# A change to a kernel

A Trainium2 kernel in raw Bass. Each change is traced through the code before it is run; then its result is given, and at the end why.

## The inputs

From the reference program:

~~~python
D_MODEL = 1024
BATCH = 1
SEQ = 256
DEPTH = 1
HEAD_DIM = 64
N_HEADS_SB = 8
N_HEADS_MOBA = 8
D_SB = N_HEADS_SB * HEAD_DIM
D_MOBA = N_HEADS_MOBA * HEAD_DIM
SB_Q_BLOCK = 128
MOBA_BLOCK = 256
MOBA_TOPK = 3
MOBA_Q_CHUNK = 16
REL_BUCKETS = 32
REL_MAX_DIST = 128
N_EXPERTS = 32
TOP_K = 4
D_EXPERT = D_MODEL
SWIGLU_LIMIT = 7.0
SWIGLU_ALPHA = 1.702
RMS_EPS = 1e-6
IN_SPLIT_POINTS = (D_SB, 2 * D_SB, 3 * D_SB, 3 * D_SB + D_MOBA, 3 * D_SB + 2 * D_MOBA, 3 * D_SB + 3 * D_MOBA, 3 * D_SB + 3 * D_MOBA + D_MODEL)
D_IN_PROJ = 3 * D_SB + 3 * D_MOBA + 2 * D_MODEL
kernel_name = "hybrid_stickbreak_moba_moe_block"
_gather_blocks = jax.vmap(jax.vmap(lambda blk, idx: blk[idx]))
_drawn_inputs = setup_inputs
def setup_inputs(seed: int = 0) -> dict:
    key = jax.random.key(seed)
    ks = jax.random.split(key, 15)
    f32 = jnp.float32
    nrm = lambda k, shape, s: jax.random.normal(k, shape, f32) * s
    return {
        "x": nrm(ks[0], (BATCH, SEQ, D_MODEL), 1.0),
        "norm_mix_g": 1.0 + nrm(ks[1], (DEPTH, D_MODEL), 0.02),
        "w_in": nrm(ks[2], (DEPTH, D_MODEL, D_IN_PROJ), D_MODEL ** -0.5),
        "w_proj_sb": nrm(ks[3], (DEPTH, D_SB, D_MODEL), D_SB ** -0.5),
        "w_proj_moba": nrm(ks[4], (DEPTH, D_MOBA, D_MODEL), D_MOBA ** -0.5),
        "w_out": nrm(ks[5], (DEPTH, D_MODEL, D_MODEL), D_MODEL ** -0.5),
        "rel_bias": nrm(ks[6], (REL_BUCKETS, N_HEADS_MOBA), 0.5),
        "norm_ffn_g": 1.0 + nrm(ks[7], (DEPTH, D_MODEL), 0.02),
        "w_router": nrm(ks[8], (DEPTH, D_MODEL, N_EXPERTS), D_MODEL ** -0.5),
        "b_router": nrm(ks[9], (DEPTH, N_EXPERTS), 0.01),
        "w_gate_up": nrm(ks[10], (DEPTH, N_EXPERTS, D_MODEL, 2 * D_EXPERT), D_MODEL ** -0.5),
        "b_gate_up": nrm(ks[11], (DEPTH, N_EXPERTS, 2 * D_EXPERT), 0.02),
        "w_down": nrm(ks[12], (DEPTH, N_EXPERTS, D_EXPERT, D_MODEL), D_EXPERT ** -0.5),
        "b_down": nrm(ks[13], (DEPTH, N_EXPERTS, D_MODEL), 0.02),
        "norm_final_g": 1.0 + nrm(ks[14], (D_MODEL,), 0.02),
    }
def setup_inputs(seed=0):
    import zlib
    import numpy as np
    out = dict(_drawn_inputs(seed))
    spreads = {}
    factors = {'b_gate_up': 5.383, 'b_down': 6.134, 'norm_final_g': 2.876}
    for name, (base, spread) in spreads.items():
        noise = np.random.default_rng([zlib.crc32(name.encode()), seed]).standard_normal(out[name].shape)
        drawn = base * np.exp(spread * noise) if base else spread * noise
        out[name] = __import__('jax').numpy.asarray(drawn.astype(out[name].dtype))
    for name, factor in factors.items():
        out[name] = (out[name] * factor).astype(out[name].dtype)
    return out
~~~

## The kernel

This version passes the check below. Parts that the changes do not touch are left out, as marked.

~~~python
from contextlib import ExitStack
import numpy as np
import concourse.bass as bass
from concourse import mybir
ALU = mybir.AluOpType
ACT = mybir.ActivationFunctionType
F32 = mybir.dt.float32
BF16 = mybir.dt.bfloat16
I32 = mybir.dt.int32
U32 = mybir.dt.uint32
AX_X = mybir.AxisListType.X
P = 128
HEAD_DIM = 64
REL_MAX_DIST = 128
TOP_K = 4
SWIGLU_LIMIT = 7.0
SWIGLU_ALPHA = 1.702
RMS_EPS = 1e-6
MASKED = -1.0e30
SLOTS = 64
def bucket_rows(buckets, width):
    dist = np.arange(width) - (P - 1)
# ... lines 23 to 29 left out
def hybrid_layer(nc, x, norm_mix_g, w_in, w_proj_sb, w_proj_moba, w_out, rel_bias, norm_ffn_g,
                 w_router, b_router, w_gate_up, b_gate_up, w_down, b_down, norm_final_g,
                 bucket_onehot, out):
    D = x.shape[2]
    T = x.shape[1]
    NT = T // P
    KD = D // P
    HSB = w_proj_sb.shape[1] // HEAD_DIM
    HMB = w_proj_moba.shape[1] // HEAD_DIM
    NH = HSB + HMB
    HALF = D // 2
    E = w_router.shape[2]
    BUCKETS = rel_bias.shape[0]
    UW = bucket_onehot.shape[1]
    SCALE = HEAD_DIM ** -0.5
    RING = 12
    SLOT = 2 * D
    CH = 512
    NCH = w_in.shape[2] // CH
    TRI = 3 * P
    assert NT == 2 and KD == 8 and HSB == 8 and HMB == 8 and NCH == 10 and E == 32 and CH == HALF
    Q_SB, K_SB, V_SB, Q_MB, K_MB, V_MB = range(6)
    units = [("T", Q_SB, j) for j in range(4)] + [("T", K_SB, j) for j in range(4)]
    units += [("N", V_SB, t) for t in range(NT)]
    lead = len(units)
    first_fill = [("T", Q_MB, j) for j in range(4)] + [("T", K_MB, j) for j in range(4)]
    first_fill += [("N", c, t) for c in range(6, NCH) for t in range(NT)]
    second_fill = {3: ("N", V_MB, 0), 6: ("N", V_MB, 1)}
    fill_at, second_at = {}, {}
    for s in range(NH):
        fill_at[s] = len(units)
        units.append(first_fill[s])
        if s in second_fill:
            second_at[s] = len(units)
            units.append(second_fill[s])
    unit_no = {u: n for n, u in enumerate(units)}
    NU = len(units)
    PLACE = {c: c % 6 for c in range(NCH)}
    LAST_UNIT = {c: max(n for n, u in enumerate(units) if u[1] == c) for c in range(NCH)}
    ctx = ExitStack()
    with ctx:
        def sb(name, shape, dt=F32):
            return ctx.enter_context(nc.sbuf_tensor(name, shape, dt))
        def sem(name):
            return ctx.enter_context(nc.semaphore(name))
        bank = [ctx.enter_context(nc.psum_tensor(f"bank{i}", [P, 512], F32)) for i in range(8)]
        ring = sb("ring", [P, RING, SLOT])
        resid = sb("resid", [P, NT, D])
        scaled = sb("scaled", [P, NT, D])
        colsT = sb("colsT", [P, KD, T])
        qkT = sb("qkT", [P, 16, T])
        values = sb("values", [P, NT, D])
        gates = sb("gates", [P, NT, 2 * D])
        bias = sb("bias", [P, HMB, T])
        yT = sb("yT", [P, NH // 2, T])
        att_a = sb("att_a", [P, 2, TRI])
        att_e = sb("att_e", [P, 2, TRI])
        att_s = sb("att_s", [P, 2, TRI])
        att_w = sb("att_w", [P, 2, TRI])
        gfin = sb("gfin", [P, D])
        bgu = sb("bgu", [3 * E, 2 * D], BF16)
# ... lines 91 to 96 left out
        ident = sb("ident", [P, P])
        neg_tri = sb("neg_tri", [P, P])
        neg_one = sb("neg_one", [P, P])
        before = sb("before", [P, P], BF16)
# ... lines 101 to 108 left out
        mx = sb("mx", [P, 2, 2])
        nmx = sb("nmx", [P, 2, 2])
        rs = sb("rs", [P, 2, 2])
        rr = sb("rr", [P, 2, 2])
# ... lines 113 to 143 left out
        u_dram = nc.dram_tensor("u_scratch", (HMB, UW), F32, kind="Internal").ap()
# ... lines 145 to 164 left out
        u_ps = sem("u_ps")
        u_rd = sem("u_rd")
# ... lines 167 to 176 left out
        unit_rd = sem("unit_rd")
        z_ps = sem("z_ps")
        ln_rd = sem("ln_rd")
        softplus = sem("softplus")
        keep_rd = sem("keep_rd")
        mid_ps = sem("mid_ps")
        weight_raw = sem("weight_raw")
        weights_rd = sem("weights_rd")
        probT_rd = sem("probT_rd")
        score_rd = sem("score_rd")
        prob_raw = sem("prob_raw")
        prob_rd = sem("prob_rd")
        pv_ps = sem("pv_ps")
        pv_rd = sem("pv_rd")
# ... lines 191 to 222 left out
        dve_step = sem("dve_step")
        act_step = sem("act_step")
# ... lines 225 to 279 left out
            def experts(e0, done):
                with sp.Fori(e0, E) as e:
                    for s in range(RING):
                        sp.wait_ge(slot_used, (e + done) * RING + (s + 1 - RING))
                        load_slot(e, s)
# ... lines 285 to 292 left out
        def _(pool):
            steps = [0]
            def link(ins):
                steps[0] += 1
                ins.then_inc(pool_step, 1)
                pool.wait_ge(pool_step, steps[0])
            link(nc.gpsimd.memset(ident[:, :], 0.0))
            nc.gpsimd.affine_select(out=ident[:, :], in_=ident[:, :], compare_op=ALU.not_equal, fill=1.0, base=0,
                                    pattern=[[-1, P]], channel_multiplier=1).then_inc(consts, 1)
            nc.gpsimd.memset(neg_one[:, :], -1.0).then_inc(consts, 1)
            link(nc.gpsimd.memset(neg_tri[:, :], -1.0))
            nc.gpsimd.affine_select(out=neg_tri[:, :], in_=neg_tri[:, :], compare_op=ALU.is_ge, fill=0.0, base=0,
# ... lines 305 to 309 left out
            nc.gpsimd.iota(slot_no[:, :, :], pattern=[[0, 2 * NT], [1, SLOTS]], base=0, channel_multiplier=0,
                           allow_small_or_imprecise_dtypes=True).then_inc(consts2, 1)
            nc.gpsimd.iota(eno[:, :], pattern=[[1, E]], base=0, channel_multiplier=0,
                           allow_small_or_imprecise_dtypes=True).then_inc(consts2, 1)
            link(nc.gpsimd.memset(expert_row[:, :], 0.0))
            for a in range(3):
# ... lines 316 to 319 left out
            link(ins)
            pool.wait_ge(u_rd, 1)
            pool.dma_start(u_dram, u_sb[:, :]).then_inc(u_out, 16)
            pool.wait_ge(u_out, 16)
            pool.dma_start(bias[:, :, :], bass.AP(tensor=u_dram.tensor, offset=0, ap=[[1, P], [UW, HMB], [1, T]])
                          ).then_inc(bias_in, 16)
            def diagonal(t):
                return t.rearrange("p (b c) -> p b c", b=3)[:, 0:3:2, :]
            def mask(t, ready):
                nc.gpsimd.affine_select(out=diagonal(t), in_=diagonal(t), compare_op=ALU.is_gt, fill=0.0, base=0,
                                        pattern=[[0, 2], [1, P]], channel_multiplier=-1).then_inc(ready, 1)
            for s in range(HSB + 1):
                if s < HSB:
                    pool.wait_ge(softplus, s + 1)
                    mask(att_s[:, s % 2, :], keep_rd)
                if s >= 1:
                    pool.wait_ge(weight_raw, s)
                    mask(att_w[:, (s - 1) % 2, :], weights_rd)
            def experts(done, r):
                base = 0 if r is None else r * (E + 1)
                with pool.Fori(0, E) as e:
                    pool.wait_ge(gathered, e + (base + 1))
                    nc.gpsimd.tensor_copy(expert_sel[:, :], expert_row[:, bass.ds(e, 1)].to_broadcast([3 * E, SLOTS])
                                          ).then_inc(sel_rd, 1)
            experts(0, None)
            more_passes(pool, lambda r: experts(r * E, r))
        @block.scalar
        def _(act):
            steps = [0]
            def link(ins):
                steps[0] += 1
                ins.then_inc(act_step, 1)
                act.wait_ge(act_step, steps[0])
            def columns(n, first_bank, g0):
                for k in (2, 3, 6, 7):
                    act.wait_ge(trans_ps, n * KD + 2 * (k // 2) + 2)
                    src = bank[first_bank + k // 2][:, (k % 2) * T:(k % 2) * T + T]
                    scale = 1.0 if g0 is None else gcol[:, g0 + k:g0 + k + 1]
                    nc.scalar.activation(colsT[:, k, :], src, ACT.Copy, scale=scale).then_inc(cols_act, 1)
            def squares(t, col):
                nc.scalar.activation(scaled[:, t, :], resid[:, t, :], ACT.Square,
                                     accum_out=stat[:, col + t:col + t + 1]).then_inc(ssq, 1)
            act.wait_ge(consts, 1)
            nc.scalar.activation(stat[:, 59:60], ident[:, 0:1], ACT.Sqrt)
# ... lines 364 to 374 left out
            act.dma_start(gfin[:, :], norm_final_g.rearrange("(o d) -> o d", o=1).to_broadcast([P, D])
                          ).then_inc(late_in, 16)
            def evacuate(u):
                kind, c, j = units[u]
                act.wait_ge(unit_ps, u + 1)
                src = bank[u % 2]
                if kind == "T":
                    row = {Q_SB: 0, K_SB: 4, Q_MB: 8, K_MB: 12}[c] + j
                    dst, src = qkT[:, row, :], src[:, 0:T]
                    scale = SCALE if c in (Q_SB, Q_MB) else 1.0
                elif c in (V_SB, V_MB):
                    dst, src, scale = values[:, j, (c == V_MB) * CH:(c == V_MB) * CH + CH], src[:, :], 1.0
                else:
                    if c == 6 and j == 0:
                        act.wait_ge(piece_d, 1)
                    dst, src, scale = gates[:, j, (c - 6) * CH:(c - 5) * CH], src[:, :], 1.0
                nc.scalar.activation(dst, src, ACT.Copy, scale=scale).then_inc(unit_rd, 1)
            for u in range(lead):
                evacuate(u)
            for s in range(NH + 1):
                if s < HSB:
                    act.wait_ge(z_ps, s + 1)
                    link(nc.scalar.activation(att_a[:, s % 2, :], bank[2 + s % 3][:, 0:TRI], ACT.Abs))
                    if s == 0:
                        act.wait_ge(u_out, 16)
                    if s >= 2:
                        act.wait_ge(softplus, s - 1)
                    link(nc.scalar.activation(att_e[:, s % 2, :], att_a[:, s % 2, :], ACT.Exp, scale=-1.0))
                    nc.scalar.activation(att_e[:, s % 2, :], att_e[:, s % 2, :], ACT.Ln, bias=1.0).then_inc(ln_rd, 1)
                elif s < NH:
                    b = s % 2
                    act.wait_ge(score_rd, s - HSB + 1)
                    for q, (c0, c1) in enumerate(((0, P), (P, TRI))):
                        nc.scalar.activation(att_s[:, b, c0:c1], att_s[:, b, c0:c1], ACT.Exp, bias=nmx[:, b, q:q + 1],
                                             accum_out=rs[:, b, q:q + 1]).then_inc(prob_raw, 1)
                if s < NH:
                    evacuate(fill_at[s])
                h = s - 1
                if h >= 0:
                    act.wait_ge(mid_ps, h + 1)
                    if h >= 2:
                        act.wait_ge(pv_ps, h - 1)
                    if h < HSB:
                        nc.scalar.activation(att_w[:, h % 2, :], bank[2 + h % 3][:, 0:TRI], ACT.Exp
                                             ).then_inc(weight_raw, 1)
                    else:
                        nc.scalar.activation(att_w[:, h % 2, :], bank[6][:, 0:TRI], ACT.Copy).then_inc(probT_rd, 1)
                if s in second_at:
                    evacuate(second_at[s])
            act.wait_ge(unit_rd, NU)
            for t in range(NT):
                nc.scalar.activation(gates[:, t, :], gates[:, t, :], ACT.Sigmoid).then_inc(sigm_rd, 1)
            act.wait_ge(pv_ps, NH)
            act.dma_start(bdown_sb, b_down[0]).then_inc(late_in, 16)
            columns(1, 4, None)
            nc.scalar.activation(stat[:, 58:59], stat[:, 6:7], ACT.Sqrt)
            for t in range(NT):
                act.wait_ge(hres_rd, 2 * (t + 1))
                act.wait_ge(trans_ps, 2 * KD)
                squares(t, 8)
            act.wait_ge(rms_var, 2)
            nc.scalar.activation(stat[:, 12:14], stat[:, 10:12], ACT.Sqrt).then_inc(rms_std, 1)
            nc.scalar.activation(stat[:, 57:58], stat[:, 6:7], ACT.Exp)
            columns(2, 4, KD)
            nc.scalar.activation(pieces[0], scaled[:, :, :], ACT.Copy).then_inc(piece_rd, 1)
            act.wait_ge(logit_ps, 1)
            act.wait_ge(late_in, 16 * 7)
            nc.scalar.activation(logitT, bank[0][0:E, 0:T], ACT.Identity, bias=b_rout[:, 0:1]).then_inc(logit_rd, 1)
            act.wait_ge(piece_d, 2)
            nc.scalar.activation(pieces[1], res2, ACT.Copy).then_inc(piece_rd, 1)
            act.wait_ge(top_rd, 1)
            for t in range(NT):
                nc.scalar.activation(topp[:, t, 0:TOP_K], top[:, t, 0:TOP_K], ACT.Exp, bias=stat[:, 16 + t:17 + t],
                                     accum_out=stat[:, 18 + t:19 + t]).then_inc(pexp, 1)
            act.wait_ge(gateT_ps, 1)
            nc.scalar.activation(gateT, bank[1][0:E, 0:T], ACT.Copy).then_inc(gateT_rd, 1)
            act.wait_ge(piece_d, 3)
            nc.scalar.activation(pieces[2], res2, ACT.Copy).then_inc(piece_rd, 1)
            def experts(done):
                with act.Fori(0, E) as e:
                    nc.scalar.activation(stat[:, 61:62], stat[:, 6:7], ACT.Sigmoid)
                    act.wait_ge(gT_ps, e + (done + 1))
                    nc.scalar.activation(scatter_w[:, :, :], bank[6][:, 0:T].rearrange("p (t s) -> p t s", t=NT),
                                         ACT.Copy).then_inc(gT_rd, 1)
                    act.wait_ge(gate_rd, e + (done + 1))
                    nc.scalar.activation(sig_t, gate_t, ACT.Sigmoid, scale=SWIGLU_ALPHA).then_inc(sig_rd, 1)
                    act.wait_ge(hT_ps, e + (done + 1))
                    nc.scalar.activation(hT[:, :, :], bank[6][:, :].rearrange("p (c s) -> p c s", c=4), ACT.Copy
                                         ).then_inc(hT_rd, 1)
                    act.wait_ge(slot_used, (e + (done + 1)) * RING)
                    nc.scalar.activation(y_t, bank[6][:, :], ACT.Copy).then_inc(y_rd, 1)
            experts(0)
            more_passes(act, lambda r: experts(r * E))
# ... lines 468 to 474 left out
        def _(dve):
            steps = [0]
            V = nc.vector
            def link(ins):
                steps[0] += 1
                ins.then_inc(dve_step, 1)
                dve.wait_ge(dve_step, steps[0])
            def variance(col, n):
                dve.wait_ge(ssq, 2 * n)
# ... lines 484 to 491 left out
            def columns(n, first_bank, g0):
                for k in (0, 1, 4, 5):
                    dve.wait_ge(trans_ps, n * KD + 2 * (k // 2) + 2)
                    src = bank[first_bank + k // 2][:, (k % 2) * T:(k % 2) * T + T]
                    if g0 is None:
                        V.tensor_copy(colsT[:, k, :], src).then_inc(cols_rd, 1)
                    else:
                        V.tensor_scalar(colsT[:, k, :], src, gcol[:, g0 + k:g0 + k + 1], None, ALU.mult
                                        ).then_inc(cols_rd, 1)
# ... lines 501 to 507 left out
            link(V.tensor_copy(u_sb[:, :], bank[7][0:HMB, 0:UW]))
            V.memset(u_sb[:, 0:P - 1], MASKED).then_inc(u_rd, 1)
            dve.wait_ge(late_in, 16 * 6)
            whole, rest = gates[0:3 * E, 0, :], gates[0:3 * E, 1, :]
            link(V.tensor_copy(bgu[:, :], whole))
            link(V.tensor_tensor(rest, whole, bgu[:, :], ALU.subtract))
            link(V.tensor_copy(bgu[E:2 * E, :], gates[E:2 * E, 1, :]))
            link(V.tensor_copy(bgu[2 * E:3 * E, :], gates[2 * E:3 * E, 1, :]))
            link(V.tensor_tensor(gates[2 * E:3 * E, 0, :], gates[2 * E:3 * E, 1, :], bgu[2 * E:3 * E, :],
                                 ALU.subtract))
            V.tensor_copy(bgu[2 * E:3 * E, :], gates[2 * E:3 * E, 0, :]).then_inc(piece_d, 1)
            dve.wait_ge(bias_in, 16)
            for s in range(NH + 2):
                b = s % 2
                if s < HSB:
                    z = bank[2 + s % 3][:, 0:TRI]
                    dve.wait_ge(z_ps, s + 1)
                    dve.wait_ge(ln_rd, s + 1)
                    if s >= 2:
                        dve.wait_ge(mid_ps, s - 1)
                    V.scalar_tensor_tensor(out=att_s[:, b, :], in0=z, scalar=0.0, in1=att_e[:, b, :], op0=ALU.max,
                                           op1=ALU.add).then_inc(softplus, 1)
                elif s < NH:
                    h = s - HSB
                    z = bank[2 + s % 3]
                    dve.wait_ge(z_ps, s + 1)
                    dve.wait_ge(mid_ps, s - 1)
                    V.tensor_tensor(att_s[:, b, 0:P], z[:, 0:P], bias[:, h, P - 1::-1], ALU.add)
                    link(V.tensor_tensor(att_s[:, b, P:TRI], z[:, P:TRI], bias[:, h, ::-1], ALU.add))
                    V.reduce_max(mx[:, b, 0:1], att_s[:, b, 0:P], AX_X)
                    link(V.reduce_max(mx[:, b, 1:2], att_s[:, b, P:TRI], AX_X))
                    V.tensor_scalar(nmx[:, b, :], mx[:, b, :], -1.0, None, ALU.mult).then_inc(score_rd, 1)
                    dve.wait_ge(prob_raw, 2 * (h + 1))
                    link(V.reciprocal(rr[:, b, :], rs[:, b, :]))
                    for q, (c0, c1) in enumerate(((0, P), (P, TRI))):
                        V.tensor_scalar(att_s[:, b, c0:c1], att_s[:, b, c0:c1], rr[:, b, q:q + 1], None, ALU.mult
                                        ).then_inc(prob_rd, 1)
                h = s - 2
                if h >= 1 and h % 2 == 1:
                    pair = h // 2
                    dve.wait_ge(pv_ps, h + 1)
                    V.tensor_copy(yT[:, pair, :], bank[5 + 2 * (pair % 2)][:, 0:T]).then_inc(pv_rd, 1)
            dve.wait_ge(sigm_rd, NT)
            for m in range(2):
                for t in range(NT):
                    for c in range(2):
                        n = 4 * m + 2 * t + c
                        dve.wait_ge(out_ps, n + 1)
                        g = gates[:, t, m * D + c * CH:m * D + (c + 1) * CH]
                        link(V.tensor_tensor(g, g, bank[n % 4][:, :], ALU.mult))
                        if m == 0:
                            V.tensor_copy(stat[:, 60:61], stat[:, 6:7]).then_inc(merged, 1)
                        else:
                            V.tensor_tensor(scaled[:, t, c * CH:(c + 1) * CH], gates[:, t, c * CH:(c + 1) * CH], g,
                                            ALU.add).then_inc(merged, 1)
            columns(1, 4, None)
            for t in range(NT):
                for c in range(2):
                    dve.wait_ge(out_ps, 8 + 2 * t + c + 1)
                    part = resid[:, t, c * CH:(c + 1) * CH]
                    V.tensor_tensor(part, part, bank[2 * t + c][:, :], ALU.add).then_inc(hres_rd, 1)
            variance(8, 2)
            scale_rows(8)
# ... lines 571 to 595 left out
            link(V.tensor_tensor(chosen, chosen,
                                 topp[:, :, 0:TOP_K].rearrange("p t (j o) -> p t j o", o=1).to_broadcast(by_choice),
                                 ALU.mult))
            V.reduce_sum(gate_w[:, :, :], chosen.rearrange("p t j e -> p t e j"), AX_X).then_inc(weighted, 1)
            dve.wait_ge(weighted, 1)
            link(V.memset(gate_p[:, :, :], 0.0))
# ... lines 602 to 617 left out
            def experts(done, r):
                base = 0 if r is None else r * (E + 1)
                passes = 0 if r is None else r
                if r is not None:
                    dve.wait_ge(scattered, r)
                    V.tensor_scalar(slot_no[:, :, :], slot_no[:, :, :], float(SLOTS), None, ALU.add
                                    ).then_inc(pass_base, 1)
                    dve.wait_ge(pass_base, r)
                V.memset(y_t, 0.0).then_inc(y_rd, 1)
                V.memset(scatter_w[:, :, :], 0.0).then_inc(gT_rd, 1)
                one_hots(0).then_inc(onehot_rd, 1)
                dve.wait_ge(gathered, base + 1)
                take(bank[7][:, :]).then_inc(xe_rd, 1)
                with dve.Fori(0, E) as e:
                    dve.wait_ge(gathered, e + (base + 1))
                    one_hots(e + 1).then_inc(onehot_rd, 1)
                    V.tensor_tensor(onehot_w[:, :, :], slot_no[:, :, :],
                                    rank[:, :, bass.ds(e, 1)].to_broadcast([P, NT, P]), ALU.is_equal
                                    ).then_inc(pass_step, 1)
                    dve.wait_ge(pass_step, e * 3 + (done * 3 + 1))
                    dve.wait_ge(gT_rd, e + (base + 1))
                    V.tensor_tensor(onehot_g[:, :, :], onehot_w[:, :, :],
                                    gate_p[:, :, bass.ds(e, 1)].to_broadcast([P, NT, P]), ALU.mult
                                    ).then_inc(weighted_rd, 1)
                    dve.wait_ge(slot_used, (e + done) * RING + KD)
                    V.tensor_scalar(gate_t, bank[4][:, :], SWIGLU_LIMIT, None, ALU.min).then_inc(gate_rd, 1)
                    V.tensor_scalar(up_t, bank[5][:, :], SWIGLU_LIMIT, -SWIGLU_LIMIT, ALU.min, ALU.max
                                    ).then_inc(pass_step, 1)
                    dve.wait_ge(sig_rd, e + (done + 1))
                    V.tensor_tensor(sig_t, sig_t, gate_t, ALU.mult).then_inc(pass_step, 1)
                    dve.wait_ge(pass_step, e * 3 + (done * 3 + 3))
                    V.scalar_tensor_tensor(out=h_t, in0=up_t, scalar=1.0, in1=sig_t, op0=ALU.add, op1=ALU.mult
                                           ).then_inc(h_rd, 1)
                    dve.wait_ge(gathered, e + (base + 2))
                    take(bank[7][:, :]).then_inc(xe_rd, 1)
                dve.wait_ge(scattered, passes + 1)
                V.tensor_copy(stat[:, 62:63], stat[:, 6:7])
# ... lines 655 to 662 left out
            for t in range(NT):
                V.scalar_tensor_tensor(out=scaled[:, t, :], in0=resid[:, t, :], scalar=stat[:, 26 + t:27 + t],
                                       in1=gfin[:, :], op0=ALU.mult, op1=ALU.mult).then_inc(out_rd, 1)
        @block.tensor
        def _(pe):
# ... lines 668 to 670 left out
            pe.wait_ge(small_in, 64)
            tp(bank[6][:, 0:2 * KD], grow[:, :], ident[0:2 * KD, 0:2 * KD]).then_inc(gcol_ps, 1)
            mm(bank[7][0:HMB, 0:UW], rel_sb[:, :], hot_sb[:, :], start=True, stop=True).then_inc(u_ps, 1)
            def transposes(first_bank):
                for k in range(KD):
# ... lines 676 to 681 left out
            def column(n, k):
                pe.wait_ge(cols_act if (k // 2) % 2 else cols_rd, 4 * n + 2 * (k // 4) + k % 2 + 1)
            def unit(u):
                kind, c, j = units[u]
                pe.wait_ge(chunk_in[c], 16)
                if u >= 2:
                    pe.wait_ge(unit_rd, u - 1)
                w = chunk_w(c)
                for k in range(KD):
                    if u == 0:
                        column(0, k)
                    if kind == "T":
                        ins = mm(bank[u % 2][:, 0:T], w[:, k, j * P:(j + 1) * P], colsT[:, k, :], start=k == 0,
                                 stop=k == KD - 1)
                    else:
                        ins = mm(bank[u % 2][:, :], colsT[:, k, j * P:(j + 1) * P], w[:, k, :], start=k == 0,
                                 stop=k == KD - 1)
                ins.then_inc(unit_ps, 1)
            def scores(s):
                z = bank[2 + s % 3]
                if s >= 3:
                    if s - 3 < HSB:
                        pe.wait_ge(weight_raw, s - 2)
                    else:
                        pe.wait_ge(score_rd, s - 3 - HSB + 1)
                h = s % HSB
                r0 = HEAD_DIM * (h % 2)
                q = qkT[r0:r0 + HEAD_DIM, (0 if s < HSB else 8) + h // 2, :]
                k = qkT[r0:r0 + HEAD_DIM, (4 if s < HSB else 12) + h // 2, :]
                pe.wait_ge(unit_rd, unit_no[("T", K_SB if s < HSB else K_MB, h // 2)] + 1)
                if s < HSB:
                    mm(z[:, 0:T], k[:, 0:P], q, start=True, stop=True)
                    ins = mm(z[:, T:TRI], k[:, P:T], q[:, P:T], start=False, stop=True, skip_group_check=True)
                else:
                    mm(z[:, 0:P], q[:, 0:P], k[:, 0:P], start=True, stop=True)
                    ins = mm(z[:, P:TRI], q[:, P:T], k, start=True, stop=True)
                ins.then_inc(z_ps, 1)
            def middle(s):
                if s < HSB:
                    z = bank[2 + s % 3]
                    a = att_s[:, s % 2, :]
                    pe.wait_ge(keep_rd, s + 1)
                    mm(z[:, 0:T], neg_tri[:, :], a[:, 0:T], start=False, stop=True, skip_group_check=True)
                    mm(z[:, P:T], neg_one[:, :], a[:, T:TRI], start=False, stop=True, skip_group_check=True)
                    ins = mm(z[:, T:TRI], neg_tri[:, :], a[:, T:TRI], start=False, stop=True, skip_group_check=True)
                else:
                    pe.wait_ge(prob_rd, 2 * (s - HSB + 1))
                    if s > HSB:
                        pe.wait_ge(probT_rd, s - HSB)
                    for i in range(3):
                        ins = tp(bank[6][:, i * P:(i + 1) * P], att_s[:, s % 2, i * P:(i + 1) * P], ident[:, :])
                ins.then_inc(mid_ps, 1)
            def mix_values(s):
                if s < HSB:
                    pe.wait_ge(weights_rd, s + 1)
                else:
                    pe.wait_ge(probT_rd, s - HSB + 1)
                pair = s // 2
                if s == 0 or s == HSB:
                    pe.wait_ge(unit_rd, unit_no[("N", V_SB if s == 0 else V_MB, 1)] + 1)
                if pair >= 2:
                    pe.wait_ge(pv_rd, pair - 1)
                r0 = HEAD_DIM * (s % 2)
                o = bank[5 + 2 * (pair % 2)][r0:r0 + HEAD_DIM, :]
                v = values[:, :, s * HEAD_DIM:(s + 1) * HEAD_DIM]
                w = att_w[:, s % 2, :]
                mm(o[:, 0:T], v[:, 0, :], w[:, 0:T], start=True, stop=True)
                mm(o[:, P:T], v[:, 1, :], w[:, T:TRI], start=False, stop=True, skip_group_check=True).then_inc(pv_ps, 1)
            for u in range(lead):
                unit(u)
            for s in range(NH + 2):
                if s < NH:
                    scores(s)
                    unit(fill_at[s])
                if 1 <= s <= NH:
                    middle(s - 1)
                if s in second_at:
                    unit(second_at[s])
                if s >= 2:
                    mix_values(s - 2)
            for m, w in enumerate((wp_sb, wp_mb)):
                pe.wait_ge(proj_in, 16 * 2)
                pe.wait_ge(pv_rd, 4 * (m + 1))
                for t in range(NT):
                    for c in range(2):
                        n = 4 * m + 2 * t + c
                        if n == 0:
                            pe.wait_ge(unit_rd, NU)
                        if n >= 4:
                            pe.wait_ge(merged, n - 3)
                        for k in range(4):
                            ins = mm(bank[n % 4][:, :], yT[:, 4 * m + k, t * P:(t + 1) * P],
                                     w[:, k, c * CH:(c + 1) * CH], start=k == 0, stop=k == 3)
                        ins.then_inc(out_ps, 1)
# ... lines 776 to 827 left out
            def experts(done, r):
                base = 0 if r is None else r * (E + 1)
                gather(base + 1)
                if r is None:
                    pe.wait_ge(gateT_rd, 1)
                    pe.wait_ge(count_rd, 1)
                    for t in range(NT):
                        for c in range(2):
                            mm(bank[2 * t + c][:, :], gateT[:, t * P:(t + 1) * P], bdown_sb[:, c * CH:(c + 1) * CH], start=True,
                               stop=True)
                with pe.Fori(0, E) as e:
                    pe.wait_ge(sel_rd, e + (done + 1))
                    pe.wait_ge(xe_rd, e + (base + 1))
                    for i in range(2):
                        for c in range(2):
                            mm(bank[4 + i][SLOTS * c:SLOTS * (c + 1), :], expert_sel[:, :],
                               bgu[:, i * D + c * CH:i * D + (c + 1) * CH], start=True, stop=False)
                    for k in range(KD):
                        pe.wait_ge(slot_in[k], e * 16 + (done * 16 + 16))
                        for i in range(2):
                            for c in range(2):
                                ins = mm(bank[4 + i][SLOTS * c:SLOTS * (c + 1), :], xeT[:, k, :],
                                         ring[:, k, i * D + c * CH:i * D + (c + 1) * CH], start=False,
                                         stop=k == KD - 1)
                        ins.then_inc(slot_used, 1)
                        if k == 1:
                            pe.wait_ge(y_rd, e + (base + 1))
                            pe.wait_ge(gT_rd, e + (base + 1))
                            scatter()
                            pe.wait_ge(weighted_rd, e + (done + 1))
                            for t in range(NT):
                                ins = tp(bank[6][:, t * P:(t + 1) * P], onehot_g[:, t, :], ident[:, :])
                            ins.then_inc(gT_ps, 1)
                        if k == 4:
                            gather(e + (base + 2))
                    pe.wait_ge(gT_rd, e + (base + 2))
                    pe.wait_ge(h_rd, e + (done + 1))
                    for c in range(4):
                        ins = tp(bank[6][:, c * P:(c + 1) * P], h_t[:, c * P:(c + 1) * P], ident[:, :])
                    ins.then_inc(hT_ps, 1)
                    pe.wait_ge(hT_rd, e + (done + 1))
                    for s in range(4):
                        pe.wait_ge(slot_in[KD + s], e * 16 + (done * 16 + 16))
                        for j in range(2):
                            k = 2 * s + j
                            rows = hT[:, k % 4, SLOTS * (k // 4):SLOTS * (k // 4) + SLOTS]
                            for c in range(2):
                                ins = mm(bank[6][SLOTS * c:SLOTS * (c + 1), :], rows,
                                         ring[:, KD + s, j * D + c * CH:j * D + (c + 1) * CH], start=k == 0,
                                         stop=k == KD - 1)
                        ins.then_inc(slot_used, 1)
                pe.wait_ge(y_rd, base + (E + 1))
                pe.wait_ge(gT_rd, base + (E + 1))
                scatter().then_inc(scattered, 1)
            experts(0, None)
            more_passes(pe, lambda r: experts(r * E, r))
_INS = ['x', 'norm_mix_g', 'w_in', 'w_proj_sb', 'w_proj_moba', 'w_out', 'rel_bias', 'norm_ffn_g', 'w_router',
        'b_router', 'w_gate_up', 'b_gate_up', 'w_down', 'b_down', 'norm_final_g']
def kernel(**inputs):
# ... lines 887 to 892 left out
    for name, a in held.items():
        arrays[f"in_{name}_dram"] = a
        args.append(nc.dram_tensor(f"in_{name}_dram", a.shape, mybir.dt.from_np(a.dtype), kind="ExternalInput").ap())
    out = nc.dram_tensor("out_0_dram", (1, 256, 1024), F32, kind="ExternalOutput").ap()
# ... lines 897 to 900 left out
~~~

## The check

Each version is built for the chip and then run in the instruction-level simulator with its race detector on. The run must end, and the outputs must be finite and agree with the reference within bounds. A version can fail by a data race, a semaphore race, a deadlock, NaN or inf, wrong values, a read of memory that it has not written, or a refusal by the build. The simulator fills memory that was never written with NaN and refuses most reads of bytes that still belong to an earlier tile. The race detector takes semaphore waits and drains, with what follows from them, as order. Queue order serves between TensorE's matmuls and transposes, except in the row-tile case below; on another engine it does not order a compute instruction's write after an earlier compute instruction's read, whatever the distance. It also counts as data races, when nothing orders them, two engines on one PSUM bank and 32-partition quadrant, reads included; two matmuls from different row tiles of one tiling mode into one bank and quadrant; and two Pool instructions in which different Q7 cores both read or both write the same 16 partitions, the cores being counted from each operand's start partition. A wait on an engine's compute instruction covers its earlier compute instructions. Most reads of SBUF or PSUM bytes last written under another tensor's name are refused, padding included.

## Change 1, to the kernel above

~~~diff
--- before.py
+++ after.py
@@ -56,12 +56,14 @@
     first_fill += [("N", c, t) for c in range(6, NCH) for t in range(NT)]
     second_fill = {3: ("N", V_MB, 0), 6: ("N", V_MB, 1)}
     fill_at, second_at = {}, {}
-    for s in range(NH):
-        fill_at[s] = len(units)
-        units.append(first_fill[s])
-        if s in second_fill:
-            second_at[s] = len(units)
-            units.append(second_fill[s])
+    for p in range(NH // 2):
+        for s in (2 * p, 2 * p + 1):
+            fill_at[s] = len(units)
+            units.append(first_fill[s])
+        for s in (2 * p, 2 * p + 1):
+            if s in second_fill:
+                second_at[s] = len(units)
+                units.append(second_fill[s])
     unit_no = {u: n for n, u in enumerate(units)}
     NU = len(units)
     PLACE = {c: c % 6 for c in range(NCH)}
@@ -73,6 +75,10 @@
         def sem(name):
             return ctx.enter_context(nc.semaphore(name))
         bank = [ctx.enter_context(nc.psum_tensor(f"bank{i}", [P, 512], F32)) for i in range(8)]
+        z_bank = [bank[2], bank[3], bank[4], bank[7]]
+        o_bank = [bank[5], bank[6]]
+        PAIRS = NH // 2
+        SB_PAIRS = HSB // 2
         ring = sb("ring", [P, RING, SLOT])
         resid = sb("resid", [P, NT, D])
         scaled = sb("scaled", [P, NT, D])
@@ -328,13 +334,15 @@
             def mask(t, ready):
                 nc.gpsimd.affine_select(out=diagonal(t), in_=diagonal(t), compare_op=ALU.is_gt, fill=0.0, base=0,
                                         pattern=[[0, 2], [1, P]], channel_multiplier=-1).then_inc(ready, 1)
-            for s in range(HSB + 1):
-                if s < HSB:
-                    pool.wait_ge(softplus, s + 1)
-                    mask(att_s[:, s % 2, :], keep_rd)
-                if s >= 1:
-                    pool.wait_ge(weight_raw, s)
-                    mask(att_w[:, (s - 1) % 2, :], weights_rd)
+            for p in range(SB_PAIRS + 1):
+                for b in range(2):
+                    if p < SB_PAIRS:
+                        pool.wait_ge(softplus, 2 * p + b + 1)
+                        mask(att_s[:, b, :], keep_rd)
+                for b in range(2):
+                    if p >= 1:
+                        pool.wait_ge(weight_raw, 2 * (p - 1) + b + 1)
+                        mask(att_w[:, b, :], weights_rd)
             def experts(done, r):
                 base = 0 if r is None else r * (E + 1)
                 with pool.Fori(0, E) as e:
@@ -391,40 +399,53 @@
                 nc.scalar.activation(dst, src, ACT.Copy, scale=scale).then_inc(unit_rd, 1)
             for u in range(lead):
                 evacuate(u)
-            for s in range(NH + 1):
-                if s < HSB:
-                    act.wait_ge(z_ps, s + 1)
-                    link(nc.scalar.activation(att_a[:, s % 2, :], bank[2 + s % 3][:, 0:TRI], ACT.Abs))
-                    if s == 0:
+            def mark(ins):
+                steps[0] += 1
+                ins.then_inc(act_step, 1)
+                return steps[0]
+            for p in range(PAIRS + 1):
+                if p < SB_PAIRS:
+                    act.wait_ge(z_ps, p + 1)
+                    absd = [mark(nc.scalar.activation(att_a[:, b, :], z_bank[(2 * p + b) % 4][:, 0:TRI], ACT.Abs))
+                            for b in range(2)]
+                    if p == 0:
                         act.wait_ge(u_out, 16)
-                    if s >= 2:
-                        act.wait_ge(softplus, s - 1)
-                    link(nc.scalar.activation(att_e[:, s % 2, :], att_a[:, s % 2, :], ACT.Exp, scale=-1.0))
-                    nc.scalar.activation(att_e[:, s % 2, :], att_e[:, s % 2, :], ACT.Ln, bias=1.0).then_inc(ln_rd, 1)
-                elif s < NH:
-                    b = s % 2
-                    act.wait_ge(score_rd, s - HSB + 1)
-                    for q, (c0, c1) in enumerate(((0, P), (P, TRI))):
-                        nc.scalar.activation(att_s[:, b, c0:c1], att_s[:, b, c0:c1], ACT.Exp, bias=nmx[:, b, q:q + 1],
-                                             accum_out=rs[:, b, q:q + 1]).then_inc(prob_raw, 1)
-                if s < NH:
-                    evacuate(fill_at[s])
-                h = s - 1
-                if h >= 0:
-                    act.wait_ge(mid_ps, h + 1)
-                    if h >= 2:
-                        act.wait_ge(pv_ps, h - 1)
-                    if h < HSB:
-                        nc.scalar.activation(att_w[:, h % 2, :], bank[2 + h % 3][:, 0:TRI], ACT.Exp
-                                             ).then_inc(weight_raw, 1)
-                    else:
-                        nc.scalar.activation(att_w[:, h % 2, :], bank[6][:, 0:TRI], ACT.Copy).then_inc(probT_rd, 1)
-                if s in second_at:
-                    evacuate(second_at[s])
+                    if p >= 1:
+                        act.wait_ge(softplus, 2 * p)
+                    small = []
+                    for b in range(2):
+                        act.wait_ge(act_step, absd[b])
+                        small.append(mark(nc.scalar.activation(att_e[:, b, :], att_a[:, b, :], ACT.Exp, scale=-1.0)))
+                    for b in range(2):
+                        act.wait_ge(act_step, small[b])
+                        nc.scalar.activation(att_e[:, b, :], att_e[:, b, :], ACT.Ln, bias=1.0).then_inc(ln_rd, 1)
+                elif p < PAIRS:
+                    for b in range(2):
+                        act.wait_ge(score_rd, 2 * (p - SB_PAIRS) + b + 1)
+                        for q, (c0, c1) in enumerate(((0, P), (P, TRI))):
+                            nc.scalar.activation(att_s[:, b, c0:c1], att_s[:, b, c0:c1], ACT.Exp,
+                                                 bias=nmx[:, b, q:q + 1], accum_out=rs[:, b, q:q + 1]
+                                                 ).then_inc(prob_raw, 1)
+                if p < PAIRS:
+                    evacuate(fill_at[2 * p])
+                    evacuate(fill_at[2 * p + 1])
+                if p >= 1:
+                    act.wait_ge(mid_ps, p)
+                    if p >= 2:
+                        act.wait_ge(pv_ps, p - 1)
+                    for b in range(2):
+                        z = z_bank[(2 * (p - 1) + b) % 4][:, 0:TRI]
+                        if p - 1 < SB_PAIRS:
+                            nc.scalar.activation(att_w[:, b, :], z, ACT.Exp).then_inc(weight_raw, 1)
+                        else:
+                            nc.scalar.activation(att_w[:, b, :], z, ACT.Copy).then_inc(probT_rd, 1)
+                for s in (2 * p, 2 * p + 1):
+                    if s in second_at:
+                        evacuate(second_at[s])
             act.wait_ge(unit_rd, NU)
             for t in range(NT):
                 nc.scalar.activation(gates[:, t, :], gates[:, t, :], ACT.Sigmoid).then_inc(sigm_rd, 1)
-            act.wait_ge(pv_ps, NH)
+            act.wait_ge(pv_ps, PAIRS)
             act.dma_start(bdown_sb, b_down[0]).then_inc(late_in, 16)
             columns(1, 4, None)
             nc.scalar.activation(stat[:, 58:59], stat[:, 6:7], ACT.Sqrt)
@@ -517,36 +538,37 @@
                                  ALU.subtract))
             V.tensor_copy(bgu[2 * E:3 * E, :], gates[2 * E:3 * E, 0, :]).then_inc(piece_d, 1)
             dve.wait_ge(bias_in, 16)
-            for s in range(NH + 2):
-                b = s % 2
-                if s < HSB:
-                    z = bank[2 + s % 3][:, 0:TRI]
-                    dve.wait_ge(z_ps, s + 1)
-                    dve.wait_ge(ln_rd, s + 1)
-                    if s >= 2:
-                        dve.wait_ge(mid_ps, s - 1)
-                    V.scalar_tensor_tensor(out=att_s[:, b, :], in0=z, scalar=0.0, in1=att_e[:, b, :], op0=ALU.max,
-                                           op1=ALU.add).then_inc(softplus, 1)
-                elif s < NH:
-                    h = s - HSB
-                    z = bank[2 + s % 3]
-                    dve.wait_ge(z_ps, s + 1)
-                    dve.wait_ge(mid_ps, s - 1)
-                    V.tensor_tensor(att_s[:, b, 0:P], z[:, 0:P], bias[:, h, P - 1::-1], ALU.add)
-                    link(V.tensor_tensor(att_s[:, b, P:TRI], z[:, P:TRI], bias[:, h, ::-1], ALU.add))
-                    V.reduce_max(mx[:, b, 0:1], att_s[:, b, 0:P], AX_X)
-                    link(V.reduce_max(mx[:, b, 1:2], att_s[:, b, P:TRI], AX_X))
-                    V.tensor_scalar(nmx[:, b, :], mx[:, b, :], -1.0, None, ALU.mult).then_inc(score_rd, 1)
-                    dve.wait_ge(prob_raw, 2 * (h + 1))
-                    link(V.reciprocal(rr[:, b, :], rs[:, b, :]))
-                    for q, (c0, c1) in enumerate(((0, P), (P, TRI))):
-                        V.tensor_scalar(att_s[:, b, c0:c1], att_s[:, b, c0:c1], rr[:, b, q:q + 1], None, ALU.mult
-                                        ).then_inc(prob_rd, 1)
-                h = s - 2
-                if h >= 1 and h % 2 == 1:
-                    pair = h // 2
-                    dve.wait_ge(pv_ps, h + 1)
-                    V.tensor_copy(yT[:, pair, :], bank[5 + 2 * (pair % 2)][:, 0:T]).then_inc(pv_rd, 1)
+            for p in range(PAIRS + 2):
+                if p < SB_PAIRS:
+                    dve.wait_ge(z_ps, p + 1)
+                    if p >= 1:
+                        dve.wait_ge(mid_ps, p)
+                    for b in range(2):
+                        dve.wait_ge(ln_rd, 2 * p + b + 1)
+                        V.scalar_tensor_tensor(out=att_s[:, b, :], in0=z_bank[(2 * p + b) % 4][:, 0:TRI], scalar=0.0,
+                                               in1=att_e[:, b, :], op0=ALU.max, op1=ALU.add).then_inc(softplus, 1)
+                elif p < PAIRS:
+                    dve.wait_ge(z_ps, p + 1)
+                    dve.wait_ge(mid_ps, p)
+                    for b in range(2):
+                        h = 2 * (p - SB_PAIRS) + b
+                        z = z_bank[(2 * p + b) % 4]
+                        V.tensor_tensor(att_s[:, b, 0:P], z[:, 0:P], bias[:, h, P - 1::-1], ALU.add)
+                        link(V.tensor_tensor(att_s[:, b, P:TRI], z[:, P:TRI], bias[:, h, ::-1], ALU.add))
+                        V.reduce_max(mx[:, b, 0:1], att_s[:, b, 0:P], AX_X)
+                        link(V.reduce_max(mx[:, b, 1:2], att_s[:, b, P:TRI], AX_X))
+                        V.tensor_scalar(nmx[:, b, :], mx[:, b, :], -1.0, None, ALU.mult).then_inc(score_rd, 1)
+                    for b in range(2):
+                        h = 2 * (p - SB_PAIRS) + b
+                        dve.wait_ge(prob_raw, 2 * (h + 1))
+                        link(V.reciprocal(rr[:, b, :], rs[:, b, :]))
+                        for q, (c0, c1) in enumerate(((0, P), (P, TRI))):
+                            V.tensor_scalar(att_s[:, b, c0:c1], att_s[:, b, c0:c1], rr[:, b, q:q + 1], None, ALU.mult
+                                            ).then_inc(prob_rd, 1)
+                if p >= 2:
+                    pair = p - 2
+                    dve.wait_ge(pv_ps, pair + 1)
+                    V.tensor_copy(yT[:, pair, :], o_bank[pair % 2][:, 0:T]).then_inc(pv_rd, 1)
             dve.wait_ge(sigm_rd, NT)
             for m in range(2):
                 for t in range(NT):
@@ -697,68 +719,82 @@
                         ins = mm(bank[u % 2][:, :], colsT[:, k, j * P:(j + 1) * P], w[:, k, :], start=k == 0,
                                  stop=k == KD - 1)
                 ins.then_inc(unit_ps, 1)
-            def scores(s):
-                z = bank[2 + s % 3]
-                if s >= 3:
-                    if s - 3 < HSB:
-                        pe.wait_ge(weight_raw, s - 2)
+            def scores(p):
+                sticks = p < SB_PAIRS
+                j = p % SB_PAIRS
+                if p == 1:
+                    pe.wait_ge(u_rd, 1)
+                if p >= 2:
+                    if p - 2 < SB_PAIRS:
+                        pe.wait_ge(weight_raw, 2 * (p - 1))
                     else:
-                        pe.wait_ge(score_rd, s - 3 - HSB + 1)
-                h = s % HSB
-                r0 = HEAD_DIM * (h % 2)
-                q = qkT[r0:r0 + HEAD_DIM, (0 if s < HSB else 8) + h // 2, :]
-                k = qkT[r0:r0 + HEAD_DIM, (4 if s < HSB else 12) + h // 2, :]
-                pe.wait_ge(unit_rd, unit_no[("T", K_SB if s < HSB else K_MB, h // 2)] + 1)
-                if s < HSB:
-                    mm(z[:, 0:T], k[:, 0:P], q, start=True, stop=True)
-                    ins = mm(z[:, T:TRI], k[:, P:T], q[:, P:T], start=False, stop=True, skip_group_check=True)
+                        pe.wait_ge(probT_rd, 2 * (p - 1 - SB_PAIRS))
+                pe.wait_ge(unit_rd, unit_no[("T", K_SB if sticks else K_MB, j)] + 1)
+                for part in range(2):
+                    for b in range(2):
+                        z = z_bank[(2 * p + b) % 4]
+                        r0 = HEAD_DIM * b
+                        q = qkT[r0:r0 + HEAD_DIM, (0 if sticks else 8) + j, :]
+                        k = qkT[r0:r0 + HEAD_DIM, (4 if sticks else 12) + j, :]
+                        if sticks:
+                            if part == 0:
+                                ins = mm(z[:, 0:T], k[:, 0:P], q, start=True, stop=True)
+                            else:
+                                ins = mm(z[:, T:TRI], k[:, P:T], q[:, P:T], start=False, stop=True, skip_group_check=True)
+                        else:
+                            if part == 0:
+                                ins = mm(z[:, 0:P], q[:, 0:P], k[:, 0:P], start=True, stop=True)
+                            else:
+                                ins = mm(z[:, P:TRI], q[:, P:T], k, start=True, stop=True)
+                ins.then_inc(z_ps, 1)
+            def middle(p):
+                for b in range(2):
+                    z = z_bank[(2 * p + b) % 4]
+                    a = att_s[:, b, :]
+                    if p < SB_PAIRS:
+                        pe.wait_ge(keep_rd, 2 * p + b + 1)
+                        mm(z[:, 0:T], neg_tri[:, :], a[:, 0:T], start=False, stop=True, skip_group_check=True)
+                        mm(z[:, P:T], neg_one[:, :], a[:, T:TRI], start=False, stop=True, skip_group_check=True)
+                        ins = mm(z[:, T:TRI], neg_tri[:, :], a[:, T:TRI], start=False, stop=True, skip_group_check=True)
+                    else:
+                        pe.wait_ge(prob_rd, 2 * (2 * (p - SB_PAIRS) + b + 1))
+                        for i in range(3):
+                            ins = tp(z[:, i * P:(i + 1) * P], a[:, i * P:(i + 1) * P], ident[:, :])
+                ins.then_inc(mid_ps, 1)
+            def mix_values(p):
+                if p < SB_PAIRS:
+                    pe.wait_ge(weights_rd, 2 * (p + 1))
                 else:
-                    mm(z[:, 0:P], q[:, 0:P], k[:, 0:P], start=True, stop=True)
-                    ins = mm(z[:, P:TRI], q[:, P:T], k, start=True, stop=True)
-                ins.then_inc(z_ps, 1)
-            def middle(s):
-                if s < HSB:
-                    z = bank[2 + s % 3]
-                    a = att_s[:, s % 2, :]
-                    pe.wait_ge(keep_rd, s + 1)
-                    mm(z[:, 0:T], neg_tri[:, :], a[:, 0:T], start=False, stop=True, skip_group_check=True)
-                    mm(z[:, P:T], neg_one[:, :], a[:, T:TRI], start=False, stop=True, skip_group_check=True)
-                    ins = mm(z[:, T:TRI], neg_tri[:, :], a[:, T:TRI], start=False, stop=True, skip_group_check=True)
-                else:
-                    pe.wait_ge(prob_rd, 2 * (s - HSB + 1))
-                    if s > HSB:
-                        pe.wait_ge(probT_rd, s - HSB)
-                    for i in range(3):
-                        ins = tp(bank[6][:, i * P:(i + 1) * P], att_s[:, s % 2, i * P:(i + 1) * P], ident[:, :])
-                ins.then_inc(mid_ps, 1)
-            def mix_values(s):
-                if s < HSB:
-                    pe.wait_ge(weights_rd, s + 1)
-                else:
-                    pe.wait_ge(probT_rd, s - HSB + 1)
-                pair = s // 2
-                if s == 0 or s == HSB:
-                    pe.wait_ge(unit_rd, unit_no[("N", V_SB if s == 0 else V_MB, 1)] + 1)
-                if pair >= 2:
-                    pe.wait_ge(pv_rd, pair - 1)
-                r0 = HEAD_DIM * (s % 2)
-                o = bank[5 + 2 * (pair % 2)][r0:r0 + HEAD_DIM, :]
-                v = values[:, :, s * HEAD_DIM:(s + 1) * HEAD_DIM]
-                w = att_w[:, s % 2, :]
-                mm(o[:, 0:T], v[:, 0, :], w[:, 0:T], start=True, stop=True)
-                mm(o[:, P:T], v[:, 1, :], w[:, T:TRI], start=False, stop=True, skip_group_check=True).then_inc(pv_ps, 1)
+                    pe.wait_ge(probT_rd, 2 * (p - SB_PAIRS + 1))
+                if p == 0 or p == SB_PAIRS:
+                    pe.wait_ge(unit_rd, unit_no[("N", V_SB if p == 0 else V_MB, 1)] + 1)
+                if p >= 2:
+                    pe.wait_ge(pv_rd, p - 1)
+                for part in range(2):
+                    for b in range(2):
+                        s = 2 * p + b
+                        o = o_bank[p % 2][HEAD_DIM * b:HEAD_DIM * (b + 1), :]
+                        v = values[:, :, s * HEAD_DIM:(s + 1) * HEAD_DIM]
+                        w = att_w[:, b, :]
+                        if part == 0:
+                            ins = mm(o[:, 0:T], v[:, 0, :], w[:, 0:T], start=True, stop=True)
+                        else:
+                            ins = mm(o[:, P:T], v[:, 1, :], w[:, T:TRI], start=False, stop=True, skip_group_check=True)
+                ins.then_inc(pv_ps, 1)
             for u in range(lead):
                 unit(u)
-            for s in range(NH + 2):
-                if s < NH:
-                    scores(s)
-                    unit(fill_at[s])
-                if 1 <= s <= NH:
-                    middle(s - 1)
-                if s in second_at:
-                    unit(second_at[s])
-                if s >= 2:
-                    mix_values(s - 2)
+            for p in range(PAIRS + 2):
+                if p < PAIRS:
+                    scores(p)
+                    unit(fill_at[2 * p])
+                    unit(fill_at[2 * p + 1])
+                if 1 <= p <= PAIRS:
+                    middle(p - 1)
+                for s in (2 * p, 2 * p + 1):
+                    if s in second_at:
+                        unit(second_at[s])
+                if p >= 2:
+                    mix_values(p - 2)
             for m, w in enumerate((wp_sb, wp_mb)):
                 pe.wait_ge(proj_in, 16 * 2)
                 pe.wait_ge(pv_rd, 4 * (m + 1))
~~~

### Trace

1. Hunks in order.
- Unit list: order becomes fill, fill, seconds per pair.
- Banks: `z_bank` = banks 2, 3, 4, 7; `o_bank` = banks 5, 6; `PAIRS` = 8, `SB_PAIRS` = 4.
- Pool: masks go by pair, on `softplus`, `keep_rd`, `weight_raw`, `weights_rd`.
- ACT: pair loop, `mark` without an immediate wait on `act_step`; `att_a/e/s/w`; `pv_ps` final wait becomes `PAIRS`.
- DVE: pair loop on `z_ps`, `mid_ps`, `pv_ps`; `att_s`, `mx`, `nmx`, `rr`, `yT`.
- PE: `scores`, `middle`, `mix_values` by pair; `z_ps`, `mid_ps`, `pv_ps` now count to 8; new `u_rd` wait; MoBA transposes move from bank 6 into z banks.

2. Unit numbering. The lead is units 0 to 9. Pair 0 gives 10, 11; pair 1 gives 12, 13 and then `V_MB,0` = 14; pair 2 gives 15, 16; pair 3 gives 17, 18 and `V_MB,1` = 19; pair 4 starts at 20; `NU` = 28. PE and ACT both walk fill, fill, seconds, so both follow the list. Chunk waits are partly in omitted lines; `LAST_UNIT` is computed from the list.

3. Can PE and ACT stall on `unit_rd`? Unit u waits u-1. At p=1, unit 12 needs 11 and unit 13 needs 12, met by evacuations of 10 and 11, which precede any `mid_ps` wait. Unit 14 needs 13, met by evacuating 12 at ACT p=1, still before `act.wait_ge(mid_ps, p)`. At p=2, unit 16 needs 15, the evacuation of 14, which needs `mid_ps` 1 from `middle(0)`, already issued. At p=3, unit 19 needs 18, met by evacuating 17. No cycle there.

4. Stick-breaking trips. p=0: `z_ps` 1, two Abs, two Exp, two Ln, `ln_rd` 2, `softplus` 2, `keep_rd` 2. p=1: `middle(0)` gives `mid_ps` 1; ACT gives `weight_raw` 2. DVE pair 1 waits `mid_ps` 1, so `att_s` is free. p=2: `scores(2)` waits `weight_raw` 2; `middle(1)` waits `keep_rd` 3, 4; `mix_values(0)` waits `weights_rd` 2, which Pool p=1 gives; ACT then meets `pv_ps` 1 and overwrites `att_w`. DVE p=2 meets `pv_ps` 1 and gives `pv_rd` 1, before `mix_values(2)` needs it.

5. Transition and MoBA trips. PE p=4: `scores(4)` waits `weight_raw` 6 (ACT p=3), and `unit_rd` 16 (unit 15, ACT p=2). DVE p=4 waits `z_ps` 5 and `mid_ps` 4, gives `score_rd` 1, 2, and then waits `prob_raw` 2, 4. ACT p=4 waits `score_rd` first, so that pair goes through. PE p=5: `middle(4)` waits `prob_rd` 2, 4 from DVE p=4. ACT p=5 needs `score_rd` 3, which needs `mid_ps` 5 from that `middle(4)`; units 22 and 23 before it need only `unit_rd` 21, 22 from ACT p=4. Closed. PE p=6: `probT_rd` 2, from ACT p=5.

6. Last trips. `middle(7)` at p=8 waits `prob_rd` 14 and 16; DVE p=7 supplies 16. ACT p=8 needs `mid_ps` 8 and `pv_ps` 7; `mix_values(6)` at PE p=8 needs `probT_rd` 6, from ACT p=7. `mix_values(7)` at p=9 needs `probT_rd` 8 and `pv_rd` 6. DVE p=9 copies pair 7, so `pv_rd` ends at 8, matching `4 * (m + 1)`. `pv_ps` ends at 8, matching `PAIRS`. Printed waits on the three rescaled semaphores all match; whether an omitted line of another engine waits on them cannot be seen.

7. Does bank 7 as a z bank clash with the bias product? DVE reads `bank[7][0:HMB, 0:UW]` before `.then_inc(u_rd, 1)`, and that copy is linked. First write as z is `scores(1)`, behind `if p == 1: pe.wait_ge(u_rd, 1)`. `u_rd` comes before the DVE's `late_in` wait, so there is no cycle either.

8. Does bank 6 as an o bank clash with the `gcol` transpose? First write is `mix_values(1)`. The copy to `gcol` is omitted, but the scales in `columns` are slices of `gcol`, and unit 0 waits `column(0, k)` for all k. If `columns(0, ...)` takes its scale from `gcol`, as `g0` in the printed code suggests, the read is ordered.

9. Row tiles: heads b=0 and b=1 start at partitions 0 and 64, different row tiles issued adjacently. The index `(2 * p + b) % 4` gives b=0 banks 2 and 4, b=1 banks 3 and 7, for every p. No bank ever gets both row tiles. `middle` uses all 128 rows and follows `keep_rd` or `prob_rd`, which descend from `z_ps`.

10. Do interleaved groups in `mix_values` lose partial sums? b=0 `start=True`, then b=1 `start=True` in the same bank, then b=0 `start=False` on `o[:, P:T]`. The Trainium skill's PSUM page says the flag clears only the bank by the quadrants written, and groups in different quadrants of one bank are independent. b=0 writes quadrants 0, 1 and b=1 quadrants 2, 3. Both have K=128, so one row tile. The sum stands.

11. In `scores`, part 0 clears its own bank and part 1 lands in columns T:TRI with clear bits, so it overwrites; `middle` then accumulates. For MoBA both parts use `start=True` and nothing accumulates. The transposes then overwrite z: DVE read z before `score_rd`, hence before `prob_rd`. The `tp` helper already wrote three blocks repeatedly into one bank without accumulating.

12. Same-bank readers. Abs and the softplus op both read z. Before Ln b=0 ACT has passed `absd[0]` and `absd[1]`, so `ln_rd` 2p+1 covers both Abs. ACT's att_w read follows `mid_ps`, after DVE is done with that z. ACT's and DVE's other reads are on other banks.

13. `mark`: two increments of `act_step` may be outstanding, from the same engine. Each Exp waits `absd[b]`, each Ln waits `small[b]`, so read-after-write on `att_a` and `att_e` is by semaphore. The next pair's Abs over `att_a` follows `small`, already waited. Next Exp over `att_e` follows `softplus` 2p. The `u_out` wait still precedes the first write of `att_e`; `att_a` slot 1 is now written before it, and the aliases of the scratch are omitted.

14. DVE small buffers. Rewriting `mx` and `nmx` at p=5 follows `prob_raw` 4, which follows `score_rd`. `rr` is rewritten after `mid_ps` 5, which follows `prob_rd` 4. `rs` is rewritten by ACT after `score_rd` 3, after the linked reciprocal.

15. Leaving the loop: projections write banks 0 to 3. Banks 2 and 3 were last read by ACT for pair 6, covered by `probT_rd` 6; banks 4 and 7 by `probT_rd` 8; banks 5 and 6 by `pv_rd` 8 at m=1. The bank 4 to 7 transposes come later on PE.

16. Forecast: no printed line gives a fault. The riskiest new access is `scores(1)` into bank 7, closed by `pe.wait_ge(u_rd, 1)`; the remaining doubt is in omitted waits on the rescaled semaphores. The version should pass.

Verdict before the run: it passes the check (chance of passing: 86 in 100).

### Result

The version passed the check. It also gave the right result on a Trainium2 chip.

## Why change 1 passed

A near version failed with a data race:

~~~text
PsumBankConflict: PSUM bank conflict (core 0): PE WRITE(bank7) and the earlier DVE READ(bank7) both use PSUM bank 7, partitions 0-31, and nothing orders them: the earlier instruction is DVE instruction #10 and engine PE is only synchronized with DVE instructions through #9.
Prior Instruction I-779 : DVE TensorCopy wait:S[u_ps]>=1 out=[dt.float32@att_e_set:[[768, 8], [1, 384]]] in=[dt.float32@bank7_set:[[512, 8], [1, 384]]]  update:S[dve_step]++1
[cut]
~~~

From that version to this one:

~~~diff
--- before.py
+++ after.py
@@ -723,4 +723,6 @@
                 sticks = p < SB_PAIRS
                 j = p % SB_PAIRS
+                if p == 1:
+                    pe.wait_ge(u_rd, 1)
                 if p >= 2:
                     if p - 2 < SB_PAIRS:
~~~

The change most easily breaks where it makes bank 7 a score bank: `z_bank = [bank[2], bank[3], bank[4], bank[7]]`. DVE reads the bias product there, in `V.tensor_copy(u_sb[:, :], bank[7][0:HMB, 0:UW])`, on 8 partitions of the quadrant 0-31.

In the old kernel PE next wrote bank 7 in `mix_values(2)`. It first waits on `weights_rd`, which Pool raises only after its own `pool.wait_ge(u_rd, 1)`, so the read was ordered through Pool. Now `scores(1)` writes bank 7 for b=1 before `middle(0)`, PE's first wait on a Pool mask.

The near version differs only by lacking `if p == 1:` with `pe.wait_ge(u_rd, 1)`. Its message names the DVE TensorCopy from bank 7 (I-779, DVE instruction #10) and a PE write, with PE synchronized only through #9. The PE instruction is not printed in the part shown; likely it is the first b=1 matmul of `scores(1)`. `u_rd` is raised by the memset after the linked copy, so waiting on it covers the copy.

The deciding rule, one bank and quadrant for one engine at a time, is in the message and on the Trainium skill's PSUM page. The near version on a chip: not run.

The trace in hindsight. Step 7 decided it: it found the DVE read of bank 7, placed the first new write in `scores(1)`, and closed it with the `u_rd` wait. The message confirms that nothing else orders the two. 

Step 13 left open which buffer the bias scratch shares. The message's output is `att_e_set`, so the copy writes into `att_e`, and `act.wait_ge(u_out, 16)` still precedes the first Exp into it; the early write to `att_a` slot 1 does not touch that copy. Step 8 rested on the left-out copy to `gcol`, and steps 2 and 6 on left-out waits; the pass settles these for the simulator.

To carry over. When a PSUM bank is moved to an earlier use, look for its last setup-time reader on another engine and check that the new first writer waits on it, since the old order may have come through a third engine's semaphore.
